# A change to a kernel

A Trainium2 kernel in Tile. Each change is traced through the code before it is run; then its result is given, and at the end why.

## The inputs

From the reference program:

~~~python
D_MODEL = 2048
BATCH = 1
SEQ = 256
DEPTH = 1
HEAD_DIM = 128
N_ATTN_HEADS = 8
ATTN_W = N_ATTN_HEADS * HEAD_DIM
DILATED_PATTERNS = ((128, 1), (512, 4), (2048, 16))
BAND_BLOCK = 128
N_GLA_HEADS = 4
GLA_DK = 128
GLA_DV = 256
GLA_KW = N_GLA_HEADS * GLA_DK
GLA_VW = N_GLA_HEADS * GLA_DV
GLA_GATE_RANK = 16
GLA_TAU = 16.0
GLA_CHUNK = 64
MIX_COLS = 3 * ATTN_W + 2 * GLA_KW + 2 * GLA_VW + GLA_GATE_RANK
N_MEM = 256
N_XATTN_HEADS = 4
XATTN_W = N_XATTN_HEADS * HEAD_DIM
D_FF = 5632
ROPE_THETA = 10000.0
EPS = 1e-6
NEG = -1e30
kernel_name = "hybrid_dilated_gla_macaron_layer"
_drawn_inputs = setup_inputs
def setup_inputs(seed: int = 0) -> dict:
    key = jax.random.key(seed)
    ks = iter(jax.random.split(key, 32))
    L = DEPTH
    def w(shape, fan_in):
        return jax.random.normal(next(ks), shape, jnp.float32) * (fan_in ** -0.5)
    def gain(shape):
        return 1.0 + 0.02 * jax.random.normal(next(ks), shape, jnp.float32)
    return {
        "x": jax.random.normal(next(ks), (BATCH, SEQ, D_MODEL), jnp.float32),
        "mem": jax.random.normal(next(ks), (BATCH, N_MEM, D_MODEL), jnp.float32),
        "ffn1_norm": gain((L, D_MODEL)),
        "ffn1_w_gate": w((L, D_MODEL, D_FF), D_MODEL),
        "ffn1_w_up": w((L, D_MODEL, D_FF), D_MODEL),
        "ffn1_w_down": w((L, D_FF, D_MODEL), D_FF),
        "mix_norm": gain((L, D_MODEL)),
        "w_in": w((L, D_MODEL, MIX_COLS), D_MODEL),
        "attn_q_norm": gain((L, HEAD_DIM)),
        "attn_k_norm": gain((L, HEAD_DIM)),
        "gla_w_gate2": w((L, GLA_GATE_RANK, GLA_KW), GLA_GATE_RANK),
        "gla_b_gate2": 0.01 * jax.random.normal(next(ks), (L, GLA_KW), jnp.float32),
        "gla_out_norm": gain((L, GLA_DV)),
        "w_out": w((L, ATTN_W + GLA_VW, D_MODEL), ATTN_W + GLA_VW),
        "xattn_norm": gain((L, D_MODEL)),
        "mem_norm": gain((L, D_MODEL)),
        "xattn_w_q": w((L, D_MODEL, XATTN_W), D_MODEL),
        "xattn_w_k": w((L, D_MODEL, XATTN_W), D_MODEL),
        "xattn_w_v": w((L, D_MODEL, XATTN_W), D_MODEL),
        "xattn_q_norm": gain((L, HEAD_DIM)),
        "xattn_k_norm": gain((L, HEAD_DIM)),
        "xattn_w_o": w((L, XATTN_W, D_MODEL), XATTN_W),
        "ffn2_norm": gain((L, D_MODEL)),
        "ffn2_w_gate": w((L, D_MODEL, D_FF), D_MODEL),
        "ffn2_w_up": w((L, D_MODEL, D_FF), D_MODEL),
        "ffn2_w_down": w((L, D_FF, D_MODEL), D_FF),
    }
def setup_inputs(seed=0):
    import zlib
    import numpy as np
    out = dict(_drawn_inputs(seed))
    spreads = {}
    factors = {'ffn1_norm': 5.372,
     'mix_norm': 3.38,
     'attn_q_norm': 8.0,
     'attn_k_norm': 8.0,
     'gla_b_gate2': 8.0,
     'gla_out_norm': 7.755,
     'xattn_norm': 8.0,
     'mem_norm': 8.0,
     'xattn_q_norm': 8.0,
     'xattn_k_norm': 8.0,
     'ffn2_norm': 7.815}
    for name, (base, spread) in spreads.items():
        noise = np.random.default_rng([zlib.crc32(name.encode()), seed]).standard_normal(out[name].shape)
        drawn = base * np.exp(spread * noise) if base else spread * noise
        out[name] = __import__('jax').numpy.asarray(drawn.astype(out[name].dtype))
    for name, factor in factors.items():
        out[name] = (out[name] * factor).astype(out[name].dtype)
    return out
~~~

## The kernel

This version passes the check below. Parts that the changes do not touch are left out, as marked.

~~~python
from contextlib import ExitStack
import concourse.bass as bass
import concourse.tile as tile
from concourse import mybir
from concourse.masks import make_identity
from concourse._compat import with_exitstack
F32 = mybir.dt.float32
F32R = mybir.dt.float32r
U32 = mybir.dt.uint32
AF = mybir.ActivationFunctionType
ALU = mybir.AluOpType
AX = mybir.AxisListType
PSUM = bass.MemoryType.PSUM
P = 128
S = 256
TT = S // P
D = 2048
NC = D // 512
FF = 5632
NF = FF // 512
EPS = 1e-6
NEG = 1e30
HD = 128
CH = 64
WPRI = 200
WARM = 10
PR0 = 10
PR1 = 9
ATT = 4
XK = 7
MEML = 3
SCD = 1
SCI = 1
ROPE = 8
XPRI = 170
MEM0 = 2
MEMS = 3
UB = 36
SB = 6
FRAW = 3
FWB = 3
PARTS = ((0, 1, 2, 3), (4, 5, 6, 7), (8, 9, 10))
@with_exitstack
def layer_kernel(ctx: ExitStack, tc: tile.TileContext, A: dict, out: bass.AP):
    nc = tc.nc
    V, SC, G, PE, SY = nc.vector, nc.scalar, nc.gpsimd, nc.tensor, nc.sync
    con = ctx.enter_context(tc.tile_pool(name="con", bufs=1))
    wp = ctx.enter_context(tc.tile_pool(name="wp", bufs=3))
    ws = ctx.enter_context(tc.tile_pool(name="ws", bufs=FWB))
    sp = ctx.enter_context(tc.tile_pool(name="sp", bufs=SB))
    st = ctx.enter_context(tc.tile_pool(name="st", bufs=16))
    pa = ctx.enter_context(tc.tile_pool(name="pa", bufs=4, space=PSUM))
    pm = ctx.enter_context(tc.tile_pool(name="pm", bufs=4, space=PSUM))
    phase = {}
    def open_phase(name, half_step):
        phase.update(half_step=half_step, loads=0,
                     pool=tc.alloc_tile_pool(name=name, bufs=1, reuse_waits="tile"))
    def close_phase():
        phase["pool"].release()
    def U(shape, dt, name):
        return phase["pool"].tile(shape, dt, tag="u", name=name, bufs=UB)
    def FT(tag, bufs, shape, dt, name):
        return phase["pool"].tile(shape, dt, tag=tag, name=name, bufs=bufs)
    def W2(shape, name, dt=F32):
        return sp.tile(shape, dt, tag="w", name=name)
    def ST(n, name):
        return st.tile([P, n], F32, tag="st", name=name)
    def PM(shape, name):
        return pm.tile(shape, F32, tag="ps", name=name)
    pend = []
    def later(n, fn):
        pend.append([n, fn])
    def tick():
        due = []
        for e in pend:
            e[0] -= 1
            if e[0] <= 0:
                due.append(e)
        for e in due:
            pend.remove(e)
            e[1]()
    gain = con.tile([P, 82], F32, name="gain")
    xload, wload = [], []
    open_phase("half1", True)
    with tc.high_priority(100000):
        SY.dma_start(gain, A["gains"])
        for g in range(3):
            raw = wp.tile([P, 4, 512], F32, tag="raw", name="raw")
            wload.append(raw)
            step = 2 if g else 1
            xr = FT("h", 8, [P, 4, S], F32, "xr")
            xload.append(xr)
            for k in range(0, 4, step):
                SY.dma_start(xr[:, k:k + step], A["xT"][g, :, k:k + step])
                SY.dma_start(raw[:, k:k + step], A["ffn1_w_gate"][0, g, :, k:k + step])
    xs = [con.tile([P, TT, 512], F32, name=f"x{c}") for c in range(NC)]
    def load(W, c, g):
        if wload:
            return wload.pop(0)
        kn, n = W.shape[-2:]
        with tc.high_priority(WPRI):
            phase["loads"] += 1
            if phase["half_step"] and phase["loads"] % 2:
                raw = FT("raw", FRAW, [P, kn, n], F32, "raw")
            else:
                raw = wp.tile([P, kn, n], F32, tag="raw", name="raw")
            SY.dma_start(raw, W[c, g])
        return raw
    def split(wh, wl, src):
        SC.copy(wh, src)
        V.tensor_sub(wl, src, wh.bitcast(F32))
    def split_tiles(kn, n):
        return tuple(ws.tile([P, kn, n], F32R, tag=x, name=x) for x in ("wh", "wl"))
    def wgroup(W, c, g, fine=None):
        raw = load(W, c, g)
        n = W.shape[-1]
        kn = W.shape[-2]
        with tc.high_priority(WPRI):
            wh, wl = split_tiles(kn, n)
            for i in range(kn if fine else 1):
                d = slice(i, i + 1) if fine else slice(0, kn)
                if fine:
                    fine(i)
                split(wh[:, d], wl[:, d], raw[:, d])
        ks = [(kn * g + kk, wh[:, kk], wl[:, kk]) for kk in range(kn)]
        yield ks[:kn // 2]
        yield ks[kn // 2:]
    def mm3(acc, lhs, half, first, last, ts=range(TT), seeded=False):
        for t in ts:
            for i, (k, wh, wl) in enumerate(half):
                lh, ll = lhs(k, t)
                PE.matmul(acc[t], lh, wh, start=first and i == 0, stop=False, skip_group_check=seeded)
                PE.matmul(acc[t], lh, wl, start=False, stop=False, skip_group_check=seeded)
                PE.matmul(acc[t], ll, wh, start=False, stop=last and i == len(half) - 1, skip_group_check=seeded)
    def sums_of(ga, gb, put):
        (ah, al), (bh, bl) = ga, gb
        fa, fb = (FT("h", 8, [P, 4, S], F32, n) for n in ("fa", "fb"))
        V.tensor_add(fa, ah.bitcast(F32), al.bitcast(F32))
        V.tensor_add(fb, bh.bitcast(F32), bl.bitcast(F32))
        t0, t1 = slice(0, P), slice(P, S)
        sa, sb = (FT("h", 8, [P, 2, 4, P], F32, n) for n in ("sa", "sb"))
        V.tensor_sub(sa[:, 0], fa[:, :, t1], fb[:, :, t1])
        V.tensor_sub(sa[:, 1], sa[:, 0], fa[:, :, t0])
        V.tensor_sub(sb[:, 0], fa[:, :, t0], fa[:, :, t1])
        V.tensor_add(sb[:, 1], fb[:, :, t0], sa[:, 1])
        for i, x in enumerate((sa, sb)):
            split(*put(i), x)
    def product(acc, lhs, w, start):
        wh, wl = w
        first = start
        for i, j, w in ((0, 0, wh), (1, 0, wh), (0, 1, wl)):
            for k in range(4):
                PE.matmul(acc, lhs(k)[i], w[:, k], start=first, stop=j == 1 and k == 3, skip_group_check=not start)
                first = False
        tick()
    def strassen(Wl, cl, Wr, cr, lhs, ab, sums, groups):
        a, b = ab
        ral, rar = load(Wl, cl, a), load(Wr, cr, a)
        rbr, rbl = load(Wr, cr, b), load(Wl, cl, b)
        def parts(src):
            with tc.high_priority(WPRI):
                wh, wl = split_tiles(4, 512)
                split(wh, wl, src)
            return wh, wl
        def add(dst, x, y):
            with tc.high_priority(WPRI):
                V.tensor_add(dst, x, y)
        def accumulate(dst, x):
            with tc.high_priority(WPRI):
                G.dma_start(dst, x, accum_op=ALU.add)
        def of(g, t):
            return lambda k: lhs(4 * g + k, t)
        def s_(i):
            return lambda k: tuple(x[:, i, k] for x in sums)
        x, y = PM([P, 512], "x"), PM([P, 512], "y")
        c0l, c0r, c1r = (pa.tile([P, 512], F32, tag="acc", name="acc") for _ in range(3))
        product(x, of(a, 0), parts(ral), True)
        with tc.high_priority(WPRI):
            SC.copy(c0l, x)
        add(ral, ral, rar)
        accumulate(rar, rbr)
        product(y, s_(0), parts(ral), True)
        with tc.high_priority(WPRI):
            ys = W2([P, 512], "ys")
            SC.copy(ys, y)
        add(ral, ral, rbr)
        product(x, s_(1), parts(ral), False)
        with tc.high_priority(WPRI):
            V.tensor_sub(c0r, ys, x)
        product(c0l, of(b, 0), parts(rbl), False)
        accumulate(ral, rbl)
        product(x, s_(2), parts(rar), False)
        with tc.high_priority(WPRI):
            V.tensor_sub(c1r, ys, x)
        product(c0r, s_(3), parts(rbr), False)
        accs = ((c0l, x), (c0r, c1r))
        for i, g in enumerate(groups):
            for acc, W, c in zip(accs, (Wl, Wr), (cl, cr)):
                for h, half in enumerate(wgroup(W, c, g)):
                    mm3(acc, lhs, half, False, i == len(groups) - 1 and h == 1, seeded=True)
                    tick()
                if i == 0 and W is Wl and c == cl:
                    product(x, of(b, 1), parts(ral), False)
        return accs
    def proj(W, c, lhs, groups, fine=None, last=False):
        n = W.shape[-1]
        acc = [pa.tile([P, n], F32, tag="acc", name="acc") for _ in range(TT)]
        groups = list(groups)
        for i, g in enumerate(groups):
            if fine and i:
                fine(4 * i)
            if last and i == len(groups) - 1:
                both = [w for half in wgroup(W, c, g) for w in half]
                for t in range(TT):
                    mm3(acc, lhs, both, i == 0, True, (t,))
                break
            for h, half in enumerate(wgroup(W, c, g, fine if i == 0 else None)):
                mm3(acc, lhs, half, i == 0 and h == 0, i == len(groups) - 1 and h == 1)
                tick()
        return acc
    def split_from_psum(hi, lo, ps):
        SC.copy(hi, ps)
        V.tensor_sub(lo, ps, hi.bitcast(F32))
    xT = {}
    def xtiles(c):
        hi = con.tile([P, 4, S], F32R, name=f"xTh{c}", tag=f"xTh{c}")
        lo = con.tile([P, 4, S], F32R, name=f"xTl{c}", tag=f"xTl{c}")
        xT[c] = (hi, lo)
        return hi, lo
    def packed_load(src, k0, n):
        xr = U([P, n, S], F32, "xr")
        SY.dma_start(xr, src[k0 // 4, :, k0 % 4:k0 % 4 + n])
        return xr
    def packed(xr, k0, n, hi, lo, g0):
        if n == 1:
            SC.activation(xr[:, 0], xr[:, 0], AF.Copy, scale=gain[:, g0 + k0:g0 + k0 + 1])
        else:
            G.tensor_tensor(xr, xr, gain[:, g0 + k0:g0 + k0 + n].unsqueeze(2).broadcast_to([P, n, S]), op=ALU.mult)
        SC.copy(hi, xr)
        V.tensor_sub(lo, xr, hi.bitcast(F32))
    def sumsq(c, src, ss):
        for t in range(TT):
            junk = W2([P, 512], "junk")
            SC.activation(junk, src[:, t], AF.Square, accum_out=ss[:, t, c:c + 1])
    def norm_chunk(c, src, g0, ss):
        sumsq(c, src, ss)
        def turn():
            hi, lo = xtiles(c)
            for t in range(TT):
                tp = PM([P, 4, P], "tp")
                for j in range(4):
                    PE.transpose(tp[:, j], src[:, t, j * P:(j + 1) * P], ident)
                xg = W2([P, 4, P], "xg")
                V.tensor_tensor(xg, tp, gain[:, g0 + 4 * c:g0 + 4 * c + 4].unsqueeze(2).broadcast_to([P, 4, P]),
                                op=ALU.mult)
                sl = slice(t * P, (t + 1) * P)
                SC.copy(hi[:, :, sl], xg)
                V.tensor_sub(lo[:, :, sl], xg, hi[:, :, sl].bitcast(F32))
        later(1, turn)
    def lhs_x(k, t):
        hi, lo = xT[k // 4]
        sl = slice(t * P, (t + 1) * P)
        return hi[:, k % 4, sl], lo[:, k % 4, sl]
    def rpow(dst, src):
        G.tensor_tensor(dst, src, mhalf[:, :src.shape[1]], op=ALU.pow)
    def rstd_of(ss, name):
        tot = ST(TT, name + "t")
        V.tensor_reduce(tot, ss, axis=AX.X, op=ALU.add)
        ms = ST(TT, name + "m")
        V.tensor_scalar(ms, tot, 1.0 / D, EPS, op0=ALU.mult, op1=ALU.add)
        r = con.tile([P, TT], F32, name=name)
        rpow(r, ms)
        return r
    def new_ss(name):
        return con.tile([P, TT, NC], F32, name=name)
    def ffn(pre, r, after, fine=None, last=False):
        wg, wu, wd = (A[f"{pre}_w_{n}"] for n in ("gate", "up", "down"))
        hT = {}
        def turn(f, hs):
            hi, lo = (FT("h", 8, [P, 4, S], F32R, n) for n in ("hTh", "hTl"))
            for t in range(TT):
                tp = PM([P, 4, P], "tp")
                for j in range(4):
                    PE.transpose(tp[:, j], hs[t][:, j * P:(j + 1) * P], ident)
                sl = slice(t * P, (t + 1) * P)
                split_from_psum(hi[:, :, sl], lo[:, :, sl], tp)
            hT[f] = (hi, lo)
        def lhs_h(k, t):
            sl = slice(t * P, (t + 1) * P)
            return tuple(p[:, k % 4, sl] for p in hT[k // 4])
        sums = None
        for part in PARTS:
            for f in part:
                if sums is None:
                    gate = proj(wg, f, lhs_x, range(4), fine)
                    if callable(r):
                        r = r()
                else:
                    gate, upv = strassen(wg, f, wu, f, lhs_x, (0, 1), sums, (2, 3))
                sg = []
                with tc.high_priority(WPRI):
                    for t in range(TT):
                        s = W2([P, 512], "sg")
                        SC.activation(s, gate[t], AF.Silu, scale=r[:, t:t + 1])
                        sg.append(s)
                if sums is None:
                    sums = tuple(FT(n, 1, [P, 4, 4, P], F32R, n) for n in ("sh", "sl"))
                    sums_of(xT[0], xT[1], lambda i: tuple(p[:, 2 * i:2 * i + 2] for p in sums))
                    upv = proj(wu, f, lhs_x, range(4))
                hs = []
                with tc.high_priority(WPRI):
                    for t in range(TT):
                        h = W2([P, 512], "h")
                        V.scalar_tensor_tensor(h, upv[t], r[:, t:t + 1], sg[t], op0=ALU.mult, op1=ALU.mult)
                        hs.append(h)
                later(2, lambda f=f, hs=hs: turn(f, hs))
            end = part is PARTS[-1]
            for c in range(NC):
                acc = proj(wd, c, lhs_h, part, last=last and end and c == NC - 1)
                for t in range(TT):
                    V.scalar_tensor_tensor(xs[c][:, t], acc[t], 0.5, xs[c][:, t], op0=ALU.mult, op1=ALU.add)
                if end:
                    after(c)
    def head_scale(acc, r, r2, t, scale_in, sign, name):
        sq = W2([P, 4, HD], "sq")
        SC.activation(sq, acc.rearrange("p (h d) -> p h d", d=HD), AF.Square)
        ss = ST(4, name + "s")
        V.tensor_reduce(ss, sq, axis=AX.X, op=ALU.add)
        ms = ST(4, name + "m")
        a, b = (1.0, HD * EPS) if scale_in else (1.0 / HD, EPS)
        V.tensor_scalar(ms, ss, r2[:, t:t + 1], None, op0=ALU.mult)
        V.tensor_scalar(ms, ms, a, b, op0=ALU.mult, op1=ALU.add)
        rs = ST(4, name + "r")
        rpow(rs, ms)
        f = ST(4, name + "f")
        V.tensor_scalar(f, rs, r[:, t:t + 1], sign, op0=ALU.mult, op1=ALU.mult)
        return f
    def squared(r, name):
        r2 = con.tile([P, TT], F32, name=name)
        V.tensor_mul(r2, r, r)
        return r2
    mhalf = con.tile([P, P], F32, name="mhalf")
# ... lines 343 to 347 left out
        PE.matmul(wps, mhalf, mhalf, start=True, stop=True)
    ident = con.tile([P, P], F32, name="ident")
    make_identity(nc, ident)
    def first(k):
        if k < 4:
            if k == 0:
# ... lines 354 to 358 left out
        else:
            with tc.high_priority(WPRI):
                hi, lo = xtiles(k // 4)
                if xload:
                    xr = xload.pop(0)
                else:
                    xr = FT("h", 8, [P, 4, S], F32, "xr")
                    SY.dma_start(xr, A["xT"][k // 4])
                for j in (0, 2):
                    packed(xr[:, j:j + 2], k + j, 2, hi[:, j:j + 2], lo[:, j:j + 2], 0)
    def load_x():
        ss1 = new_ss("ss1")
        for c in range(NC):
            with tc.high_priority(XPRI - 34 * c):
                SY.dma_start(xs[c], A["x"][0, :, c * 512:(c + 1) * 512].rearrange("(t p) d -> p t d", p=P))
            sumsq(c, xs[c], ss1)
        return rstd_of(ss1, "r1")
    ss2 = new_ss("ss2")
    ffn("ffn1", load_x, lambda c: norm_chunk(c, xs[c], 16, ss2), fine=first)
    r2 = rstd_of(ss2, "r2")
    close_phase()
    open_phase("middle", False)
    win = A["w_in"]
    r2sq = squared(r2, "r2sq")
    rq = con.tile([P, TT], F32, name="rq")
    V.tensor_scalar(rq, r2, float(HD) ** -0.5, None, op0=ALU.mult)
    graw = U([P, 16, 16], F32, "graw")
    SY.dma_start(graw, A["w_rank"])
    ghl = U([P, 16, 32], F32R, "ghl")
    SC.copy(ghl[:, :, 0:16], graw)
    V.tensor_sub(ghl[:, :, 16:32], graw, ghl[:, :, 0:16].bitcast(F32))
    wg2 = U([33, 512], F32, "wg2")
    SY.dma_start(wg2, A["w_rank2"])
    glrT = U([33, S], F32, "glrT")
    G.memset(glrT[32:33, :], 1.0)
    keep = U([P, P], F32, "keep")
    G.memset(keep, 1.0)
    G.memset(keep.rearrange("p (c j) -> p c j", j=CH)[:, :, 0:1], 0.0)
    hm = con.tile([P, 2], F32, name="hm")
    G.memset(hm, 0.0)
    G.memset(hm[0:CH, 0:1], 1.0)
    G.memset(hm[CH:P, 1:2], 1.0)
    cm = U([P, P], U32, "cm")
    SY.dma_start(cm, A["c_chunk"])
    gon = U([P, 256], F32, "gon")
    SY.dma_start(gon, A["gla_out_norm"][0].partition_broadcast(P))
    cnt = U([P, 384], F32, "cnt")
    SY.dma_start(cnt, A["c_count"])
    off = U([P, 384], F32, "off")
    SY.dma_start(off, A["c_mask"])
    def per_t(name):
        return [U([P, 4, P], F32, name) for _ in range(TT)]
    eb, enb, edec = per_t("eb"), per_t("enb"), per_t("edec")
    qeT, keT, kdT = per_t("qeT"), per_t("keT"), per_t("kdT")
    def gated(which, c):
        acc = proj(win, c, lhs_x, range(4))
        sc_ = []
        for t in range(TT):
            qs = U([P, 512], F32, "qs")
            SC.activation(qs, acc[t], AF.Copy, scale=(rq if which == "q" else r2)[:, t:t + 1])
            sc_.append(qs)
        def turn():
            for t in range(TT):
                tp = PM([P, 4, P], "tp")
                for j in range(4):
                    PE.transpose(tp[:, j], sc_[t][:, j * P:(j + 1) * P], ident)
                if which == "q":
                    V.tensor_mul(qeT[t], tp, eb[t])
                else:
                    V.tensor_mul(keT[t], tp, enb[t])
                    V.tensor_mul(kdT[t], tp, edec[t])
        return turn
    q_turn = gated("q", 6)
    r2b = con.tile([P, TT, 32], F32, name="r2b")
    V.tensor_copy(r2b, r2.unsqueeze(2).broadcast_to([P, TT, 32]))
    gps = PM([32, S], "gps")
    for k in range(16):
        hi, lo = xT[k // 4]
        PE.matmul(gps, ghl[:, k], hi[:, k % 4], start=(k == 0), stop=False)
        PE.matmul(gps, ghl[:, k], lo[:, k % 4], start=False, stop=(k == 15))
    rps = PM([32, S], "rps")
    for t in range(TT):
        PE.matmul(rps[:, t * P:(t + 1) * P], r2b[:, t], ident, start=True, stop=True)
    rrow = W2([32, S], "rrow")
    SC.copy(rrow, rps)
    V.tensor_mul(glrT[0:32, :], gps, rrow)
    def decays():
        zps, lzs = [], []
        for t in range(TT):
            zp = PM([P, 4, P], "zp")
            for h in range(4):
                PE.matmul(zp[:, h], wg2[:, h * P:(h + 1) * P], glrT[:, t * P:(t + 1) * P], start=True, stop=True)
            zps.append(zp)
        for t in range(TT):
            lz = U([P, 4, P], F32, "lz")
            SC.activation(lz, zps[t], AF.Abs)
            lzs.append(lz)
        for t in range(TT):
            SC.activation(lzs[t], lzs[t], AF.Exp, scale=-1.0)
        for t in range(TT):
            SC.activation(lzs[t], lzs[t], AF.Ln, bias=1.0)
        for t in range(TT):
            la = U([P, 4, P], F32, "la")
            V.scalar_tensor_tensor(la, zps[t], 0.0, lzs[t], op0=ALU.min, op1=ALU.subtract)
            cb = U([P, 4, P], F32, "cb")
            for h in range(4):
                V.tensor_tensor_scan(cb[:, h], keep, la[:, h], 0.0, op0=ALU.mult, op1=ALU.add)
            cb4 = cb.rearrange("p h (c j) -> p (h c) j", j=CH)
            bd = U([P, 8, CH], F32, "bd")
            V.tensor_tensor(bd, cb4[:, :, CH - 1:CH].broadcast_to([P, 8, CH]), cb4, op=ALU.subtract)
            SC.activation(eb[t], cb, AF.Exp, scale=1.0 / 16.0)
            SC.activation(enb[t], cb, AF.Exp, scale=-1.0 / 16.0)
            SC.activation(edec[t].rearrange("p h (c j) -> p (h c) j", j=CH), bd, AF.Exp, scale=1.0 / 16.0)
    later(1, decays)
    later(7, q_turn)
    k_turn = gated("k", 7)
    kd = []
    def kd_turn():
        for t in range(TT):
            tp = PM([P, 4, P], "tp")
            for j in range(4):
                PE.transpose(tp[:, j], kdT[t][:, j], ident)
            for c in range(2 if t == 0 else 1):
                k_ = U([P, 4, P], F32, "kd")
                SC.activation(k_, tp, AF.Copy, scale=hm[:, c:c + 1])
                kd.append(k_)
    at = per_t("at")
    for t in range(TT):
        G.memset(at[t], 0.0)
    def gated_scores():
        for t in range(TT):
            ap = PM([P, 4, P], "ap")
            for h in range(4):
                PE.matmul(ap[:, h], keT[t][:, h], qeT[t][:, h], start=True, stop=True)
            V.copy_predicated(at[t], cm.unsqueeze(1).broadcast_to([P, 4, P]), ap)
    later(1, k_turn)
    later(3, gated_scores)
    later(4, kd_turn)
    vg = [[U([P, 512], F32, "vg") for _ in range(TT)] for _ in range(2)]
    og = [[U([P, 512], F32, "og") for _ in range(TT)] for _ in range(2)]
    sts = {}
    orr = {}
    def states(p2):
        for c in range(3):
            t, j = c // 2, c % 2
            dsp = PM([P, 2, 256], "dsp")
            for hh in range(2):
                PE.matmul(dsp[:, hh], kd[c][:, 2 * p2 + hh], vg[p2][t][:, hh * 256:hh * 256 + 256], start=True, stop=True)
            sh = U([P, 2, 256], F32, "sh")
            if c == 0:
                SC.copy(sh, dsp)
            else:
                for hh in range(2):
                    V.scalar_tensor_tensor(sh[:, hh], sts[p2, c - 1][:, hh],
                                           eb[t][:, 2 * p2 + hh, j * CH + CH - 1:j * CH + CH], dsp[:, hh],
                                           op0=ALU.mult, op1=ALU.add)
            sts[p2, c] = sh
    def outputs(p2):
        oss = ST(4, "oss")
        for t in range(TT):
            op = PM([P, 2, 256], "op")
            for hh in range(2):
                h = 2 * p2 + hh
                PE.matmul(op[:, hh], at[t][:, h], vg[p2][t][:, hh * 256:hh * 256 + 256], start=True, stop=True)
                for c in (2 * t, 2 * t + 1):
                    if c:
                        rows = slice((c % 2) * CH, (c % 2) * CH + CH)
                        PE.matmul(op[rows, hh], qeT[t][:, h, rows], sts[p2, c - 1][:, hh], start=False,
                                  stop=False, skip_group_check=True)
            SC.copy(og[p2][t], op.rearrange("p a b -> p (a b)"))
            for hh in range(2):
                junk = W2([P, 256], "junk")
                SC.activation(junk, og[p2][t][:, hh * 256:hh * 256 + 256], AF.Square,
                              accum_out=oss[:, 2 * t + hh:2 * t + hh + 1])
        om = ST(4, "om")
        V.tensor_scalar(om, oss, 1.0 / 256, EPS, op0=ALU.mult, op1=ALU.add)
        rr = con.tile([P, 4], F32, name=f"orr{p2}")
        rpow(rr, om)
        orr[p2] = rr
    for p2 in range(2):
        acc = proj(win, 8 + p2, lhs_x, range(4))
        for t in range(TT):
            SC.activation(vg[p2][t], acc[t], AF.Copy, scale=r2[:, t:t + 1])
        later(1, lambda p2=p2: states(p2))
        later(3, lambda p2=p2: outputs(p2))
    mT = {}
    def gate_turn(p2, o2s):
        for t in range(TT):
            hi = U([P, 4, P], F32R, "mTh")
            lo = U([P, 4, P], F32R, "mTl")
            tp = PM([P, 4, P], "tp")
            for j in range(4):
                PE.transpose(tp[:, j], o2s[t][:, j * P:(j + 1) * P], ident)
            split_from_psum(hi, lo, tp)
            mT[2 + p2, t] = (hi, lo)
    for p2 in range(2):
        acc = proj(win, 10 + p2, lhs_x, range(4))
        o2s = []
        for t in range(TT):
            sr = W2([P, 2, 256], "sr")
            SC.activation(sr, acc[t].rearrange("p (a b) -> p a b", b=256), AF.Silu, scale=r2[:, t:t + 1])
            gs_ = W2([P, 2, 256], "gsr")
            G.tensor_tensor(gs_, sr, gon.unsqueeze(1).broadcast_to([P, 2, 256]), op=ALU.mult)
            o2 = U([P, 512], F32, "o2")
            for hh in range(2):
                vs = slice(hh * 256, hh * 256 + 256)
                V.scalar_tensor_tensor(o2[:, vs], og[p2][t][:, vs], orr[p2][:, 2 * t + hh:2 * t + hh + 1], gs_[:, hh],
                                       op0=ALU.mult, op1=ALU.mult)
            o2s.append(o2)
        later(2, lambda p2=p2, o2s=o2s: gate_turn(p2, o2s))
    gb = W2([P, 4, HD], "gb")
    SY.dma_start(gb.rearrange("p a d -> p (a d)"), A["rope_gains"].partition_broadcast(P))
    tab = per_t("tab")
    for t in range(TT):
        SY.dma_start(tab[t], A["c_rope"][t * P:(t + 1) * P])
        G.tensor_tensor(tab[t], tab[t], gb, op=ALU.mult)
    T = {}
    pn = {}
    def roped(which, g, i, c):
        acc = proj(win, c, lhs_x, range(4))
        qns = []
        for t in range(TT):
            f = head_scale(acc[t], r2, r2sq, t, which == "q", 1.0, which)
            un = W2([P, 4, 2, 64], "un")
            for h in range(4):
                SC.activation(un[:, h].rearrange("p s d -> p (s d)"), acc[t][:, h * HD:(h + 1) * HD], AF.Copy,
                              scale=f[:, h:h + 1])
            a_ = tab[t][:, 2 * i].unsqueeze(1).broadcast_to([P, 4, HD])
            t1 = W2([P, 4, HD], "t1")
            G.tensor_tensor(t1, un.rearrange("p h s d -> p h (s d)"), a_, op=ALU.mult)
            t2 = W2([P, 4, 2, 64], "t2")
            for s in range(2):
                b_ = tab[t][:, 2 * i + 1, 64 * s:64 * s + 64].unsqueeze(1).broadcast_to([P, 4, 64])
                V.tensor_tensor(t2[:, :, s], un[:, :, 1 - s], b_, op=ALU.mult)
            qn = U([P, 4, HD], F32, "qn")
            V.tensor_add(qn, t1, t2.rearrange("p h s d -> p h (s d)"))
            qns.append(qn)
        def turn():
            for h0 in (0, 2):
                tp = PM([P, 2, TT, P], "tp")
                for j in range(2):
                    for t in range(TT):
                        PE.transpose(tp[:, j, t], qns[t][:, h0 + j], ident)
                dst = U([P, 2, S], F32, which + "T")
                SC.copy(dst, tp.rearrange("p a t d -> p a (t d)"))
                T[which, g, h0] = dst
        later(ROPE, turn)
    def scores(g, h0):
        qT, kT = T["q", g, h0], T["k", g, h0]
        for j in range(2):
            h = h0 + j
            sc = PM([P, 384], "sc")
            PE.matmul(sc[:, 0:128], qT[:, j, 0:128], kT[:, j, 0:128], start=True, stop=True)
            PE.matmul(sc[:, 128:384], qT[:, j, 128:256], kT[:, j, :], start=True, stop=True)
            s_ = W2([P, 384], "s_")
            mn = ST(2, "mn")
            den = ST(2, "den")
            p_ = W2([P, 384], "p_")
            pc = U([P, 384], F32, "pc")
            for t, sl in ((0, slice(0, 128)), (1, slice(128, 384))):
                V.tensor_tensor_reduce(s_[:, sl], sc[:, sl], off[:, sl], 1.0, 3e38, ALU.add, ALU.min, mn[:, t:t + 1])
                SC.activation(p_[:, sl], s_[:, sl], AF.Exp, bias=mn[:, t:t + 1], scale=-1.0)
                V.scalar_tensor_tensor(pc[:, sl], p_[:, sl], 1.0, cnt[:, sl], op0=ALU.mult, op1=ALU.mult,
                                       accum_out=den[:, t:t + 1])
            rd = ST(2, "rd")
            V.reciprocal(rd, den)
            for t, sl in ((0, slice(0, 128)), (1, slice(128, 384))):
                SC.activation(pc[:, sl], pc[:, sl], AF.Copy, scale=rd[:, t:t + 1])
            pn[g, h] = pc
    def probs_turn(g):
        for h in range(4):
            tp = PM([P, 3, P], "tp")
            for j in range(3):
                PE.transpose(tp[:, j], pn[g, h][:, j * P:(j + 1) * P], ident)
            pT = U([P, 3, P], F32, "pT")
            SC.copy(pT, tp)
            pn[g, h] = pT
    def attend(g, va):
        for h0 in (0, 2):
            hi = U([P, 2, S], F32R, "mTh")
            lo = U([P, 2, S], F32R, "mTl")
            op = PM([P, 2, S], "op")
            for j in range(2):
                h = h0 + j
                hs = slice(h * HD, (h + 1) * HD)
                PE.matmul(op[:, j], va[0][:, hs], pn[g, h][:, 0:2].rearrange("p a b -> p (a b)"), start=True, stop=False)
                PE.matmul(op[:, j, 128:256], va[1][:, hs], pn[g, h][:, 2], start=False, stop=True)
            split_from_psum(hi, lo, op)
            mT[g, "h", h0] = (hi, lo)
    def values(g):
        acc = proj(win, 4 + g, lhs_x, range(4))
        va = []
        for t in range(TT):
            v_ = U([P, 512], F32, "va")
            SC.activation(v_, acc[t], AF.Copy, scale=r2[:, t:t + 1])
            va.append(v_)
        later(ATT, lambda: attend(g, va))
    def lhs_m(k, t):
        g = k // 4
        if g >= 2:
            return tuple(p[:, k % 4] for p in mT[g, t])
        return tuple(p[:, k % 2, t * P:(t + 1) * P] for p in mT[g, "h", k % 4 // 2 * 2])
    roped("q", 0, 0, 0)
    roped("k", 0, 1, 2)
    later(ROPE + SCD, lambda: scores(0, 0))
    later(ROPE + SCD + SCI, lambda: scores(0, 2))
    roped("q", 1, 0, 1)
    later(PR0, lambda: probs_turn(0))
    roped("k", 1, 1, 3)
    later(ROPE + SCD, lambda: scores(1, 0))
    later(ROPE + SCD + SCI, lambda: scores(1, 2))
    ssm = new_ss("ssm")
    mm = {}
    def mem_chunk(c):
        xrs = [packed_load(A["memT"], 4 * c + j, 2) for j in (0, 2)]
        def split():
            for j in (0, 2):
                hi = U([P, 2, S], F32R, "memh")
                lo = U([P, 2, S], F32R, "meml")
                packed(xrs[j // 2], 4 * c + j, 2, hi, lo, 48)
                mm[2 * c + j // 2] = (hi, lo)
        later(MEML, split)
    def mem_sq(c):
        for t in range(TT):
            mr = U([P, 512], F32, "mr")
            SY.dma_start(mr, A["mem"][0, t * P:(t + 1) * P, c * 512:(c + 1) * 512])
            junk = W2([P, 512], "junk")
            SC.activation(junk, mr, AF.Square, accum_out=ssm[:, t, c:c + 1])
    def lhs_mem(k, t):
        return tuple(p[:, k % 2, t * P:(t + 1) * P] for p in mm[k // 2])
    for c in range(NC):
        later(MEM0 + MEMS * c, lambda c=c: mem_chunk(c))
    values(0)
    later(PR1, lambda: probs_turn(1))
    values(1)
    for c in range(NC):
        later(1 + c, lambda c=c: mem_sq(c))
    def heads_T(acc, r, rsq, which, gcol, n):
        uns = []
        for t in range(TT):
# ... lines 699 to 702 left out
            uns.append(un)
        def turn():
            for h0 in (0, 2):
                tp = PM([P, 2, TT, P], "tp")
                for j in range(2):
                    for t in range(TT):
                        PE.transpose(tp[:, j, t], uns[t][:, h0 + j], ident)
                dst = U([P, 2, S], F32, which + "T")
                SC.activation(dst, tp.rearrange("p a t d -> p a (t d)"), AF.Copy, scale=gain[:, gcol:gcol + 1])
                T["x" + which, h0] = dst
        later(n, turn)
    acc = proj(A["xattn_w_k"], 0, lhs_mem, range(4))
# ... lines 715 to 719 left out
        acc = proj(A["w_out"], c, lhs_m, (2, 3, 0, 1))
# ... lines 721 to 725 left out
    acc = proj(A["xattn_w_q"], 0, lhs_x, range(4))
# ... lines 727 to 744 left out
    def xprobs_turn(h0):
        for h in (h0, h0 + 1):
            tp = PM([P, 2, TT, P], "tp")
            for t in range(TT):
                for j in range(2):
                    PE.transpose(tp[:, j, t], xp[h][:, t, j * P:(j + 1) * P], ident)
            pT = U([P, 2, S], F32, "pT")
            SC.copy(pT, tp.rearrange("p a b c -> p a (b c)"))
            xp[h] = pT
# ... lines 754 to 758 left out
    def xattend(h0, vm):
        hi = U([P, 2, S], F32R, "oh")
        lo = U([P, 2, S], F32R, "ol")
        op = PM([P, 2, S], "op")
        for a in range(2):
            for j in range(2):
                PE.matmul(op[:, a], vm[:, j, a * HD:(a + 1) * HD], xp[h0 + a][:, j], start=(j == 0), stop=(j == 1))
        split_from_psum(hi, lo, op)
        ox[h0 // 2] = (hi, lo)
    def lhs_o(k, t):
        return tuple(p[:, k % 2, t * P:(t + 1) * P] for p in ox[k // 2])
    for hv in range(2):
        acc = proj(A["xattn_w_v"], hv, lhs_mem, range(2))
# ... lines 772 to 777 left out
    for c in range(0, NC, 2):
        pair = (c, c + 1)
        acc = {d: [pa.tile([P, 512], F32, tag="acc", name="acc") for _ in range(TT)] for d in pair}
        gens = {d: wgroup(wo, d, 0) for d in pair}
        for h in range(2):
            for d in pair:
                mm3(acc[d], lhs_o, next(gens[d]), h == 0, h == 1)
                tick()
        for d in pair:
            for t in range(TT):
                V.tensor_add(xs[d][:, t], acc[d][t], xs[d][:, t])
            norm_chunk(d, xs[d], 64, ss4)
    r4 = rstd_of(ss4, "r4")
    close_phase()
    def store(c):
        for t in range(TT):
            SC.dma_start(out[0, t * P:(t + 1) * P, c * 512:(c + 1) * 512], xs[c][:, t])
    open_phase("half2", True)
    ffn("ffn2", r4, store, last=True)
    close_phase()
    assert not pend
def _pack(w, n=512):
    import numpy as np
    w = np.asarray(w)
    kn = 2048 // n
    K, N = w.shape
    return np.ascontiguousarray(w.reshape(K // (P * kn), kn, P, N // n, n).transpose(3, 0, 2, 1, 4))
def _columns(x):
    import numpy as np
    return np.ascontiguousarray(np.asarray(x).T.reshape(NC, 4, P, S).transpose(0, 2, 1, 3))
def _layouts(a):
    import numpy as np
# ... lines 810 to 837 left out
    cnt = np.zeros((S, S), np.float32)
    for w, r in ((128, 1), (512, 4), (2048, 16)):
        cnt += (j <= i) & ((i - j) % r == 0) & ((i - j) // r <= w // r)
    cnt = np.concatenate([cnt[:P, :P], cnt[P:]], axis=1)
# ... lines 842 to 845 left out
def kernel(**inputs):
# ... lines 847 to 853 left out
    for name, a in list(_layouts(inputs).items()) + list(_constants().items()):
        a = _np.ascontiguousarray(a)
        arrays[f"in_{name}_dram"] = a
        args[name] = nc.dram_tensor(f"in_{name}_dram", a.shape, _mybir.dt.from_np(a.dtype), kind="ExternalInput").ap()
    out = nc.dram_tensor("out_0_dram", (1, S, D), F32, kind="ExternalOutput").ap()
# ... lines 859 to 863 left out
~~~

## The check

Each version is built for the chip and then run in the instruction-level simulator with its race detector on. The run must end, and the outputs must be finite and agree with the reference within bounds. A version can fail by a data race, a semaphore race, a deadlock, NaN or inf, wrong values, a read of memory that it has not written, or a refusal by the build. The simulator fills memory that was never written with NaN and refuses most reads of bytes that still belong to an earlier tile. Tile gives a tile its slot at its first write; tiles of one tag take their slots in the order in which the code first writes them, while other ready work may be reordered; a deadlock over slots is found when the kernel is built. The race detector takes semaphore waits and drains, with what follows from them, as order. Queue order serves between TensorE's matmuls and transposes, except in the row-tile case below; on another engine it does not order a compute instruction's write after an earlier compute instruction's read, whatever the distance. It also counts as data races, when nothing orders them, two engines on one PSUM bank and 32-partition quadrant, reads included; two matmuls from different row tiles of one tiling mode into one bank and quadrant; and two Pool instructions in which different Q7 cores both read or both write the same 16 partitions, the cores being counted from each operand's start partition. A wait on an engine's compute instruction covers its earlier compute instructions. Most reads of SBUF or PSUM bytes last written under another tensor's name are refused, padding included.

## Change 1, to the kernel above

~~~diff
--- before.py
+++ after.py
@@ -35,7 +35,8 @@
 XPRI = 170
 MEM0 = 2
 MEMS = 3
-UB = 36
+UB = 24
+MB = 12
 SB = 6
 FRAW = 3
 FWB = 3
@@ -52,15 +53,21 @@
     pa = ctx.enter_context(tc.tile_pool(name="pa", bufs=4, space=PSUM))
     pm = ctx.enter_context(tc.tile_pool(name="pm", bufs=4, space=PSUM))
     phase = {}
-    def open_phase(name, half_step):
-        phase.update(half_step=half_step, loads=0,
-                     pool=tc.alloc_tile_pool(name=name, bufs=1, reuse_waits="tile"))
+    dr = ctx.enter_context(tc.tile_pool(name="dr", bufs=1, space=bass.MemoryType.DRAM))
+    def open_phase(name, raws):
+        phase.update(raws=raws, loads=0, pool=tc.alloc_tile_pool(name=name, bufs=1, reuse_waits="tile"))
     def close_phase():
         phase["pool"].release()
+    def open_stage(name, raws):
+        phase.update(raws=raws, loads=0, stage=tc.alloc_tile_pool(name=name, bufs=1, reuse_waits="tile"))
+    def close_stage():
+        phase.pop("stage").release()
     def U(shape, dt, name):
         return phase["pool"].tile(shape, dt, tag="u", name=name, bufs=UB)
     def FT(tag, bufs, shape, dt, name):
-        return phase["pool"].tile(shape, dt, tag=tag, name=name, bufs=bufs)
+        return phase.get("stage", phase["pool"]).tile(shape, dt, tag=tag, name=name, bufs=bufs)
+    def MT(shape, dt, name):
+        return phase["stage"].tile(shape, dt, tag="m", name=name, bufs=MB)
     def W2(shape, name, dt=F32):
         return sp.tile(shape, dt, tag="w", name=name)
     def ST(n, name):
@@ -81,7 +88,7 @@
             e[1]()
     gain = con.tile([P, 82], F32, name="gain")
     xload, wload = [], []
-    open_phase("half1", True)
+    open_phase("half1", FRAW)
     with tc.high_priority(100000):
         SY.dma_start(gain, A["gains"])
         for g in range(3):
@@ -93,15 +100,15 @@
             for k in range(0, 4, step):
                 SY.dma_start(xr[:, k:k + step], A["xT"][g, :, k:k + step])
                 SY.dma_start(raw[:, k:k + step], A["ffn1_w_gate"][0, g, :, k:k + step])
-    xs = [con.tile([P, TT, 512], F32, name=f"x{c}") for c in range(NC)]
+    xs = [con.tile([P, TT, 512], F32, tag=f"x{c}", name=f"x{c}") for c in range(NC)]
     def load(W, c, g):
         if wload:
             return wload.pop(0)
         kn, n = W.shape[-2:]
         with tc.high_priority(WPRI):
             phase["loads"] += 1
-            if phase["half_step"] and phase["loads"] % 2:
-                raw = FT("raw", FRAW, [P, kn, n], F32, "raw")
+            if phase["raws"] and phase["loads"] % 2 == 0:
+                raw = FT("raw", phase["raws"], [P, kn, n], F32, "raw")
             else:
                 raw = wp.tile([P, kn, n], F32, tag="raw", name="raw")
             SY.dma_start(raw, W[c, g])
@@ -132,19 +139,29 @@
                 PE.matmul(acc[t], lh, wh, start=first and i == 0, stop=False, skip_group_check=seeded)
                 PE.matmul(acc[t], lh, wl, start=False, stop=False, skip_group_check=seeded)
                 PE.matmul(acc[t], ll, wh, start=False, stop=last and i == len(half) - 1, skip_group_check=seeded)
-    def sums_of(ga, gb, put):
+    def sums_of(ga, gb, scratch, put):
         (ah, al), (bh, bl) = ga, gb
-        fa, fb = (FT("h", 8, [P, 4, S], F32, n) for n in ("fa", "fb"))
+        fa, fb, sa, sb = scratch()
         V.tensor_add(fa, ah.bitcast(F32), al.bitcast(F32))
         V.tensor_add(fb, bh.bitcast(F32), bl.bitcast(F32))
         t0, t1 = slice(0, P), slice(P, S)
-        sa, sb = (FT("h", 8, [P, 2, 4, P], F32, n) for n in ("sa", "sb"))
         V.tensor_sub(sa[:, 0], fa[:, :, t1], fb[:, :, t1])
         V.tensor_sub(sa[:, 1], sa[:, 0], fa[:, :, t0])
         V.tensor_sub(sb[:, 0], fa[:, :, t0], fa[:, :, t1])
         V.tensor_add(sb[:, 1], fb[:, :, t0], sa[:, 1])
+        sums = []
         for i, x in enumerate((sa, sb)):
-            split(*put(i), x)
+            h, l = (put(2 * i + j, [P, 2, 4, P]) for j in range(2))
+            split(h, l, x)
+            sums.append((h, l))
+        return sums
+    def h_scratch():
+        return tuple(FT("h", 8, s, F32, n) for n, s in
+                     (("fa", [P, 4, S]), ("fb", [P, 4, S]), ("sa", [P, 2, 4, P]), ("sb", [P, 2, 4, P])))
+    def raw_scratch():
+        f = wp.tile([P, 2, 4, S], F32, tag="raw", name="f")
+        d = wp.tile([P, 2, 2, 4, P], F32, tag="raw", name="s")
+        return f[:, 0], f[:, 1], d[:, 0], d[:, 1]
     def product(acc, lhs, w, start):
         wh, wl = w
         first = start
@@ -171,7 +188,7 @@
         def of(g, t):
             return lambda k: lhs(4 * g + k, t)
         def s_(i):
-            return lambda k: tuple(x[:, i, k] for x in sums)
+            return lambda k: tuple(x[:, i % 2, k] for x in sums[i // 2])
         x, y = PM([P, 512], "x"), PM([P, 512], "y")
         c0l, c0r, c1r = (pa.tile([P, 512], F32, tag="acc", name="acc") for _ in range(3))
         product(x, of(a, 0), parts(ral), True)
@@ -304,8 +321,7 @@
                         SC.activation(s, gate[t], AF.Silu, scale=r[:, t:t + 1])
                         sg.append(s)
                 if sums is None:
-                    sums = tuple(FT(n, 1, [P, 4, 4, P], F32R, n) for n in ("sh", "sl"))
-                    sums_of(xT[0], xT[1], lambda i: tuple(p[:, 2 * i:2 * i + 2] for p in sums))
+                    sums = sums_of(xT[0], xT[1], h_scratch, lambda i, s: FT("s", 4, s, F32R, "s"))
                     upv = proj(wu, f, lhs_x, range(4))
                 hs = []
                 with tc.high_priority(WPRI):
@@ -374,10 +390,16 @@
             sumsq(c, xs[c], ss1)
         return rstd_of(ss1, "r1")
     ss2 = new_ss("ss2")
-    ffn("ffn1", load_x, lambda c: norm_chunk(c, xs[c], 16, ss2), fine=first)
+    kept = [dr.tile([P, TT, 512], F32, name=f"kept{c}") for c in range(NC)]
+    def normed(c):
+        SY.dma_start(kept[c], xs[c])
+        norm_chunk(c, xs[c], 16, ss2)
+    ffn("ffn1", load_x, normed, fine=first)
     r2 = rstd_of(ss2, "r2")
     close_phase()
-    open_phase("middle", False)
+    open_phase("middle", 0)
+    with tc.high_priority(WPRI):
+        mixs = sums_of(xT[0], xT[1], raw_scratch, lambda i, s: con.tile(s, F32R, tag=f"x{i}", name="s"))
     win = A["w_in"]
     r2sq = squared(r2, "r2sq")
     rq = con.tile([P, TT], F32, name="rq")
@@ -391,27 +413,24 @@
     SY.dma_start(wg2, A["w_rank2"])
     glrT = U([33, S], F32, "glrT")
     G.memset(glrT[32:33, :], 1.0)
-    keep = U([P, P], F32, "keep")
+    small = U([P, 512], F32, "small")
+    keep, gon, cm = small[:, 0:P], small[:, P:3 * P], small[:, 3 * P:].bitcast(U32)
     G.memset(keep, 1.0)
     G.memset(keep.rearrange("p (c j) -> p c j", j=CH)[:, :, 0:1], 0.0)
     hm = con.tile([P, 2], F32, name="hm")
     G.memset(hm, 0.0)
     G.memset(hm[0:CH, 0:1], 1.0)
     G.memset(hm[CH:P, 1:2], 1.0)
-    cm = U([P, P], U32, "cm")
     SY.dma_start(cm, A["c_chunk"])
-    gon = U([P, 256], F32, "gon")
     SY.dma_start(gon, A["gla_out_norm"][0].partition_broadcast(P))
-    cnt = U([P, 384], F32, "cnt")
-    SY.dma_start(cnt, A["c_count"])
-    off = U([P, 384], F32, "off")
-    SY.dma_start(off, A["c_mask"])
     def per_t(name):
         return [U([P, 4, P], F32, name) for _ in range(TT)]
     eb, enb, edec = per_t("eb"), per_t("enb"), per_t("edec")
     qeT, keT, kdT = per_t("qeT"), per_t("keT"), per_t("kdT")
-    def gated(which, c):
-        acc = proj(win, c, lhs_x, range(4))
+    open_stage("pairs", FRAW)
+    def pair(cl, cr):
+        return strassen(win, cl, win, cr, lhs_x, (0, 1), mixs, (2, 3))
+    def gated(which, acc):
         sc_ = []
         for t in range(TT):
             qs = U([P, 512], F32, "qs")
@@ -428,20 +447,20 @@
                     V.tensor_mul(keT[t], tp, enb[t])
                     V.tensor_mul(kdT[t], tp, edec[t])
         return turn
-    q_turn = gated("q", 6)
     r2b = con.tile([P, TT, 32], F32, name="r2b")
     V.tensor_copy(r2b, r2.unsqueeze(2).broadcast_to([P, TT, 32]))
-    gps = PM([32, S], "gps")
-    for k in range(16):
-        hi, lo = xT[k // 4]
-        PE.matmul(gps, ghl[:, k], hi[:, k % 4], start=(k == 0), stop=False)
-        PE.matmul(gps, ghl[:, k], lo[:, k % 4], start=False, stop=(k == 15))
-    rps = PM([32, S], "rps")
-    for t in range(TT):
-        PE.matmul(rps[:, t * P:(t + 1) * P], r2b[:, t], ident, start=True, stop=True)
-    rrow = W2([32, S], "rrow")
-    SC.copy(rrow, rps)
-    V.tensor_mul(glrT[0:32, :], gps, rrow)
+    def rank():
+        gps = PM([32, S], "gps")
+        for k in range(16):
+            hi, lo = xT[k // 4]
+            PE.matmul(gps, ghl[:, k], hi[:, k % 4], start=(k == 0), stop=False)
+            PE.matmul(gps, ghl[:, k], lo[:, k % 4], start=False, stop=(k == 15))
+        rps = PM([32, S], "rps")
+        for t in range(TT):
+            PE.matmul(rps[:, t * P:(t + 1) * P], r2b[:, t], ident, start=True, stop=True)
+        rrow = W2([32, S], "rrow")
+        SC.copy(rrow, rps)
+        V.tensor_mul(glrT[0:32, :], gps, rrow)
     def decays():
         zps, lzs = [], []
         for t in range(TT):
@@ -469,9 +488,10 @@
             SC.activation(eb[t], cb, AF.Exp, scale=1.0 / 16.0)
             SC.activation(enb[t], cb, AF.Exp, scale=-1.0 / 16.0)
             SC.activation(edec[t].rearrange("p h (c j) -> p (h c) j", j=CH), bd, AF.Exp, scale=1.0 / 16.0)
-    later(1, decays)
-    later(7, q_turn)
-    k_turn = gated("k", 7)
+    later(3, rank)
+    later(6, decays)
+    acc_q, acc_k = pair(6, 7)
+    q_turn, k_turn = gated("q", acc_q), gated("k", acc_k)
     kd = []
     def kd_turn():
         for t in range(TT):
@@ -491,9 +511,10 @@
             for h in range(4):
                 PE.matmul(ap[:, h], keT[t][:, h], qeT[t][:, h], start=True, stop=True)
             V.copy_predicated(at[t], cm.unsqueeze(1).broadcast_to([P, 4, P]), ap)
-    later(1, k_turn)
-    later(3, gated_scores)
-    later(4, kd_turn)
+    later(1, q_turn)
+    later(2, k_turn)
+    later(4, gated_scores)
+    later(5, kd_turn)
     vg = [[U([P, 512], F32, "vg") for _ in range(TT)] for _ in range(2)]
     og = [[U([P, 512], F32, "og") for _ in range(TT)] for _ in range(2)]
     sts = {}
@@ -535,12 +556,11 @@
         rr = con.tile([P, 4], F32, name=f"orr{p2}")
         rpow(rr, om)
         orr[p2] = rr
-    for p2 in range(2):
-        acc = proj(win, 8 + p2, lhs_x, range(4))
+    for p2, acc in enumerate(pair(8, 9)):
         for t in range(TT):
             SC.activation(vg[p2][t], acc[t], AF.Copy, scale=r2[:, t:t + 1])
-        later(1, lambda p2=p2: states(p2))
-        later(3, lambda p2=p2: outputs(p2))
+        later(1 + p2, lambda p2=p2: states(p2))
+        later(4 + p2, lambda p2=p2: outputs(p2))
     mT = {}
     def gate_turn(p2, o2s):
         for t in range(TT):
@@ -551,8 +571,7 @@
                 PE.transpose(tp[:, j], o2s[t][:, j * P:(j + 1) * P], ident)
             split_from_psum(hi, lo, tp)
             mT[2 + p2, t] = (hi, lo)
-    for p2 in range(2):
-        acc = proj(win, 10 + p2, lhs_x, range(4))
+    for p2, acc in enumerate(pair(10, 11)):
         o2s = []
         for t in range(TT):
             sr = W2([P, 2, 256], "sr")
@@ -565,7 +584,11 @@
                 V.scalar_tensor_tensor(o2[:, vs], og[p2][t][:, vs], orr[p2][:, 2 * t + hh:2 * t + hh + 1], gs_[:, hh],
                                        op0=ALU.mult, op1=ALU.mult)
             o2s.append(o2)
-        later(2, lambda p2=p2, o2s=o2s: gate_turn(p2, o2s))
+        later(2 + p2, lambda p2=p2, o2s=o2s: gate_turn(p2, o2s))
+    cnt = U([P, 384], F32, "cnt")
+    SY.dma_start(cnt, A["c_count"])
+    off = U([P, 384], F32, "off")
+    SY.dma_start(off, A["c_mask"])
     gb = W2([P, 4, HD], "gb")
     SY.dma_start(gb.rearrange("p a d -> p (a d)"), A["rope_gains"].partition_broadcast(P))
     tab = per_t("tab")
@@ -574,8 +597,7 @@
         G.tensor_tensor(tab[t], tab[t], gb, op=ALU.mult)
     T = {}
     pn = {}
-    def roped(which, g, i, c):
-        acc = proj(win, c, lhs_x, range(4))
+    def roped(which, g, i, acc):
         qns = []
         for t in range(TT):
             f = head_scale(acc[t], r2, r2sq, t, which == "q", 1.0, which)
@@ -602,7 +624,7 @@
                 dst = U([P, 2, S], F32, which + "T")
                 SC.copy(dst, tp.rearrange("p a t d -> p a (t d)"))
                 T[which, g, h0] = dst
-        later(ROPE, turn)
+        later(ROPE + i, turn)
     def scores(g, h0):
         qT, kT = T["q", g, h0], T["k", g, h0]
         for j in range(2):
@@ -658,23 +680,25 @@
         if g >= 2:
             return tuple(p[:, k % 4] for p in mT[g, t])
         return tuple(p[:, k % 2, t * P:(t + 1) * P] for p in mT[g, "h", k % 4 // 2 * 2])
-    roped("q", 0, 0, 0)
-    roped("k", 0, 1, 2)
-    later(ROPE + SCD, lambda: scores(0, 0))
-    later(ROPE + SCD + SCI, lambda: scores(0, 2))
-    roped("q", 1, 0, 1)
-    later(PR0, lambda: probs_turn(0))
-    roped("k", 1, 1, 3)
-    later(ROPE + SCD, lambda: scores(1, 0))
-    later(ROPE + SCD + SCI, lambda: scores(1, 2))
+    for g in range(2):
+        for i, acc in enumerate(pair(g, 2 + g)):
+            roped("qk"[i], g, i, acc)
+        later(ROPE + 1 + SCD, lambda g=g: scores(g, 0))
+        later(ROPE + 1 + SCD + SCI, lambda g=g: scores(g, 2))
+    later(3, lambda: probs_turn(0))
+    close_stage()
+    open_stage("memory", 0)
+    with tc.high_priority(WPRI):
+        for c in range(NC):
+            xs[c] = con.tile([P, TT, 512], F32, tag=f"x{c}", name=f"x{c}")
+            SY.dma_start(xs[c], kept[c])
     ssm = new_ss("ssm")
     mm = {}
     def mem_chunk(c):
         xrs = [packed_load(A["memT"], 4 * c + j, 2) for j in (0, 2)]
         def split():
             for j in (0, 2):
-                hi = U([P, 2, S], F32R, "memh")
-                lo = U([P, 2, S], F32R, "meml")
+                hi, lo = (MT([P, 2, S], F32R, n) for n in ("memh", "meml"))
                 packed(xrs[j // 2], 4 * c + j, 2, hi, lo, 48)
                 mm[2 * c + j // 2] = (hi, lo)
         later(MEML, split)
@@ -788,11 +812,12 @@
                 V.tensor_add(xs[d][:, t], acc[d][t], xs[d][:, t])
             norm_chunk(d, xs[d], 64, ss4)
     r4 = rstd_of(ss4, "r4")
+    close_stage()
     close_phase()
     def store(c):
         for t in range(TT):
             SC.dma_start(out[0, t * P:(t + 1) * P, c * 512:(c + 1) * 512], xs[c][:, t])
-    open_phase("half2", True)
+    open_phase("half2", FRAW)
     ffn("ffn2", r4, store, last=True)
     close_phase()
     assert not pend
~~~

### Trace

**1. Hunks in diff order.**
- Constants: `UB` 36 to 24, new `MB = 12`.
- Pools: DRAM pool `dr`. `open_phase` takes `raws`. A stage pool may sit above the phase pool, and `FT` goes to the stage if one is open. `MT` uses the stage's tag "m" with `MB` slots.
- `xs` gets explicit tags x0..x3 in `con`.
- `load`: even-numbered loads now use the phase or stage "raw" tag, odd ones `wp`.
- `sums_of` takes scratch and put functions and returns four [P,2,4,P] tiles. `raw_scratch` takes two `wp` "raw" slots. `s_` indexes `sums[i // 2]`, half `i % 2`.
- ffn1's sums use tag "s", 4 slots.
- `xs` is stored to `kept` in DRAM. The middle sums take `con` tags x0..x3, and `xs` is reloaded later.
- `keep`, `gon` and `cm` become slices of `small`. `cnt` and `off` are written later.
- The projections of `win` for columns 6/7, 8/9, 10/11, 0/2 and 1/3 become Strassen pairs, with new `later` delays.
- mem hi/lo tiles move from `U` to `MT`.
- Stage and phase closes; half2 opens with `FRAW`.

**2. Space.** The old middle pool took 36 × 2048 = 73728 bytes. The new one takes 24 × 2048 = 49152 plus pairs raw 3 × 8192 = 24576, again 73728. Memory stage: 49152 + 12 × 2048 = 73728. half1: 8 × 4096 + 4 × 4096 + 3 × 8192 = 73728, as before, since "sh"/"sl" were 8192 each. The `con` tags x{i} hold 4096-byte tiles under either name. There is no growth.

**3. Sums indexing.** `put(2 * i + j, ...)` gives tags 0,1 for `sa` and 2,3 for `sb`. `s_(0)` and `s_(1)` read `sums[0]` halves 0 and 1; `s_(2)` and `s_(3)` read `sums[1]`. Formerly `put(0)` filled rows 0:2 and `put(1)` rows 2:4. The values are identical.

**4. Does reusing tag x3 before chunk 3's turn lock up?** `norm_chunk(3, ...)` defers its transposes of `xs[3]` by one tick. The sums' last `V.tensor_sub(wl, ...)` into tag x3 is written in code before that tick. It must await the release of old `xs[3]`: the transposes, the squares, and `SY.dma_start(kept[c], xs[c])`. The transposes need `ident` and a "ps" slot. In code order "ps" tiles are x, tp, tp, y: four slots, and the turn precedes `y`. Nothing in the turn reads the sums, so other ready work can pass the blocked split. No cycle here.

**5. `wp` slots in the first pair.** First writes are f, d, `ral` (load 1, odd), `rbr` (load 3), then load 5. `rar` and `rbl` are loads 2 and 4, on stage raw. `rbr` takes f's slot after f's adds. Load 5 takes d's after the splits. Load 7 takes `rbr`'s, whose `parts(rbr)` comes in code before it. Load 6 is the third stage raw tile, and load 8 follows `rar`. Eight loads per pair keep the parity. This holds.

**6. PSUM slots.** `x` stays in "ps" through a pair. `rank` at tick 3 adds gps and rps, `y` having been copied out by then in code. `decays` at tick 6 adds two zp. The sum stays at or below 4. Chunk 3's `xT` is written at tick 1, before `rank` reads it.

**7. U tag, 24 slots.** A pair has 6 + 2 + 1 + 2 + 4 = 15 ticks. At the end of `states(1)`, live tiles are small 1, eb 2, at 2, qeT 2, kd 3, vg 4, sh 6 = 20. After pair (1,3): mT 8, cnt, off, pc 4, qn 4 = 18. The mem loads add two, and va two more. The tag is close to full but no excess shows.

**8. Stage "m": who holds its 12 slots?** `mem_chunk(c)` runs for c = 0..3; its `split` loops `for j in (0, 2)` with `hi, lo = (MT([P, 2, S], F32R, n) ...)`. That is 2 × 2 = 4 tiles per chunk, 16 in all, stored as `mm[0]`..`mm[7]`.
- First trip, c = 0: requested at tick 2, split at tick 5, tiles 1 to 4.
- c = 1: split at tick 8, tiles 5 to 8.
- c = 2: split at tick 11, tiles 9 to 12. The tag is full.
- c = 3: split at tick 14, tiles 13 to 16. `values(0)` and `values(1)` give 16 ticks, so these are written in code before the `xattn_w_k` projection.

Can tile 13 get a slot? It needs one of `mm[0]`..`mm[5]` released. A tile is released after its last accessor. `acc = proj(A["xattn_w_k"], 0, lhs_mem, range(4))` reads k = 0..15. Later, `proj(A["xattn_w_v"], hv, lhs_mem, range(2))` runs for hv = 0 and 1. For width 256, `_pack`'s `kn = 2048 // n` gives 8, so k = 0..15 again and every `mm` is read. Hence `mm[0]` is held until hv = 1 has used it.

**9. Could reordering bring hv = 1's reads forward?** Tag "acc" has four slots, given in code order of first write. The `w_k` projection takes two. Its group 3 reads `mm[6]` and `mm[7]`, which are tiles 13 to 16, so its accumulators cannot finish or be released. hv = 0 takes two more; it too needs `mm[6]` and cannot finish. hv = 1 needs two accumulators before it reads `mm[0]`, and none is left. So tile 13 waits on hv = 1, hv = 1 waits on an accumulator, and that accumulator waits on tile 13. The cycle is closed on every schedule. The left-out lines between could only add holders, not remove the printed reads.

**10. Did the old code avoid this?** The same 16 tiles drew on the 36 "u" slots, so the ceiling is new.

**11. Remaining places.** `cm` is columns 384:512 of `small`, 128 wide, and is written by DMA before `gated_scores`; `gon` is 256 wide. `xs[c]` is reloaded from `kept[c]`, written in ffn1, under the new tile's own name before the residual adds. The later `pair = (c, c + 1)` rebinds the function name only after its last call. `close_stage` precedes `close_phase`, in stack order. These close.

**12. Weighing.** Sizes, indices and raw slots hold. The "m" tag needs 16 live tiles in 12 slots, and the cycle through the accumulators leaves no escape. It is met at scheduling, before any run, so the forecast is a slot deadlock found by the build.

Verdict before the run: it deadlocks (chance of passing: 4 in 100).

### Result

The version deadlocked.

~~~text
DeadlockException: Deadlock detected!
Tile memh_7096 (needed by I-7099, InstTensorCopy from kernel.py::256) is waiting for a slot of tag 'm' of pool 'memory' (bufs=12); all of that tag's slots are held by memh_6802, memh_6807, memh_6872, memh_6877, memh_7026, memh_7031, meml_6803, meml_6808, meml_6873, meml_6878, meml_7027, meml_7032.
Tile wh_8055 (needed by I-8057, InstTensorCopy from kernel.py::117) is waiting for a slot of tag 'wh' (without tag= or offset=, a tile's tag is its name) of pool 'ws' (bufs=3); all of that tag's slots are held by wh_7308, wh_7975, wh_8025.
Tile raw_8201 (needed by I-8202, InstDMACopy from kernel.py::114) is waiting for a slot of tag 'raw' (without tag= or offset=, a tile's tag is its name) of pool 'wp' (bufs=3); all of that tag's slots are held by raw_8053, raw_8083, raw_8147.
If the tiles on a line above must be live at the same time, raise bufs= for their tag or give some of them another tag.
  line 884, in kernel: with _tile.TileContext(nc) as tc:
~~~

## Trying a fix

Step 8 found it and step 9 closed the cycle: `memh_7096`, chunk 3's first tile, is the thirteenth; the twelve holders are chunks 0 to 2's six `memh` and six `meml`. The `wh_8055` and `raw_8201` lines are backlog. `MB = 16` adds 8192 bytes; `U` has room.

~~~diff
--- before.py
+++ after.py
@@ -699,5 +699,6 @@
         def split():
             for j in (0, 2):
-                hi, lo = (MT([P, 2, S], F32R, n) for n in ("memh", "meml"))
+                make = MT if c < NC - 1 else U
+                hi, lo = (make([P, 2, S], F32R, n) for n in ("memh", "meml"))
                 packed(xrs[j // 2], 4 * c + j, 2, hi, lo, 48)
                 mm[2 * c + j // 2] = (hi, lo)
~~~

Tag "m" now gets exactly 12 tiles. In "u", chunk 3's split peaks at 21; with `va` and `mr`, or during `attend(1)`, the count reaches 24 of 24. Afterwards 16 mT and 4 memory tiles leave four slots, likely enough for the key heads' two inputs and two outputs. No bytes are added. The zero margin, the partly left-out cross attention, and a value or race fault hidden behind the deadlock are the risks; a pass is likelier than not. Chance of passing: 77 in 100.

The patched version passed the check.

The run confirms that twelve "m" slots plus four "u" tiles suffice for the build; the patched version was not run on a chip. The patch cures the fault and keeps the Strassen pairs, but draws four more tiles from the 24 "u" slots. The cause's "step 9 closed the cycle" is too strong: that step skips the `w_out` and `xattn_w_q` projections, and no message line names "acc". The forecast's count for the key heads guessed at left-out lines.

## Why change 1 failed

Tiles that must be live at the same time cannot outnumber their tag's slots, since a slot comes back only after its tile's last accessor. The rule is Tile's slot allocation, read with the readers of `lhs_mem` in the code. Before the change one "u" tag of 36 slots served the memory tiles along with the rest, so room that other tiles had left could hold them.

On a chip. The build stops while the instructions are being ordered, so no program exists and nothing reaches a chip.

The trace in hindsight. Step 8 decided it, and it holds. One step is false in part. Step 9 says "hv = 0 takes two more" directly after the `xattn_w_k` pair, but the printed `w_out` and `xattn_w_q` projections take "acc" pairs in between. The link through "an accumulator", which step 12 repeats, rests on the four "acc" slots and their code order, not on the message, which names `wh` and `raw` as full and no "acc" tile. The width of 256 in step 8 is inferred from the `vm` slices, since `_layouts` is left out, and step 9 dismisses the left-out lines by assumption. Step 7's "no excess shows" totals no peak; the patched version, which passed with four more "u" tiles, settles it.

To carry over. When tiles move to a new tag, follow each one to its last reader, across all projections that share them, and count those live together at each write. Compare the largest count with the new `bufs`, and name each other tag through which the waiting reader is held.
